# A change to a kernel

A Trainium2 kernel in raw Bass. Each change is traced through the code before it is run; then its result is given, and at the end why.

## The inputs

From the reference program:

~~~python
D_MODEL = 2048
BATCH = 1
SEQ = 512
DEPTH = 1
DEC_BATCH = 8
DEC_SEQ = 16
PAST_LEN = 512
CHUNK = 64
CONV_DIM = 1024
CONV_WIDTH = 31
DN_HEADS = 8
DN_DK = 128
DN_DV = 128
DN_KEY = DN_HEADS * DN_DK
DN_VAL = DN_HEADS * DN_DV
DN_CONV_WIDTH = 4
DN_CONV_CH = 2 * DN_KEY + DN_VAL
N_BRANCH = 2
PEER_HEADS = 8
PEER_QDIM = 256
PEER_HALF = PEER_QDIM // 2
N_KEYS = 128
N_EXPERTS = N_KEYS * N_KEYS
PEER_TOPK = 16
PEER_BLOCK = 64
EPS = 1e-6
IN_SPLITS = (2 * CONV_DIM, DN_CONV_CH, DN_HEADS, DN_HEADS, DN_VAL, N_BRANCH * D_MODEL)
IN_DIM = sum(IN_SPLITS)
kernel_name = 'streaming_conv_gdn_peer'
_drawn_inputs = setup_inputs
def setup_inputs(seed: int = 0) -> dict:
    key = jax.random.key(seed)
    ks = jax.random.split(key, 32)
    f32 = jnp.float32
    def nrm(k, shape, s):
        return jax.random.normal(k, shape, f32) * s
    L = DEPTH
    dt = jnp.exp(jax.random.uniform(ks[13], (L, DN_HEADS), f32, np.log(1e-3), np.log(1e-1)))
    return {
        'x_prompt': nrm(ks[0], (BATCH, SEQ, D_MODEL), 1.0),
        'x_sample': nrm(ks[1], (DEC_BATCH, DEC_SEQ, D_MODEL), 1.0),
        'state_conformer_conv': nrm(ks[2], (L, DEC_BATCH, CONV_WIDTH - 1, CONV_DIM), 0.5),
        'state_delta_conv': nrm(ks[3], (L, DEC_BATCH, DN_CONV_WIDTH - 1, DN_CONV_CH), 1.0),
        'state_delta': nrm(ks[4], (L, DEC_BATCH, DN_HEADS, DN_DK, DN_DV), 0.1),
        'norm_mix_g': 1.0 + nrm(ks[5], (L, D_MODEL), 0.02),
        'w_in': nrm(ks[6], (L, D_MODEL, IN_DIM), D_MODEL ** -0.5),
        'conv_dw_w': nrm(ks[7], (L, CONV_WIDTH, CONV_DIM), CONV_WIDTH ** -0.5),
        'conv_dw_b': nrm(ks[8], (L, CONV_DIM), 0.02),
        'conv_ln_g': 1.0 + nrm(ks[9], (L, CONV_DIM), 0.02),
        'conv_ln_b': nrm(ks[10], (L, CONV_DIM), 0.02),
        'conv_pw2': nrm(ks[11], (L, CONV_DIM, D_MODEL), CONV_DIM ** -0.5),
        'dn_conv_w': nrm(ks[12], (L, DN_CONV_WIDTH, DN_CONV_CH), DN_CONV_WIDTH ** -0.5),
        'dn_a_log': jnp.log(jax.random.uniform(ks[14], (L, DN_HEADS), f32, 1.0, 16.0)),
        'dn_dt_bias': dt + jnp.log(-jnp.expm1(-dt)),
        'dn_norm_g': 1.0 + nrm(ks[15], (L, DN_DV), 0.02),
        'dn_w_o': nrm(ks[16], (L, DN_VAL, D_MODEL), DN_VAL ** -0.5),
        'w_out': nrm(ks[17], (L, D_MODEL, D_MODEL), D_MODEL ** -0.5),
        'norm_ffn_g': 1.0 + nrm(ks[18], (L, D_MODEL), 0.02),
        'peer_w_q': nrm(ks[19], (L, D_MODEL, PEER_HEADS * PEER_QDIM), D_MODEL ** -0.5),
        'peer_sub_keys': nrm(ks[20], (L, PEER_HEADS, 2, N_KEYS, PEER_HALF), PEER_HALF ** -0.5),
        'peer_u': nrm(ks[21], (L, N_EXPERTS, D_MODEL), D_MODEL ** -0.5),
        'peer_v': nrm(ks[22], (L, N_EXPERTS, D_MODEL), 0.5),
        'norm_final_g': 1.0 + nrm(ks[23], (D_MODEL,), 0.02),
    }
def setup_inputs(seed=0):
    import zlib
    import numpy as np
    out = dict(_drawn_inputs(seed))
    spreads = {}
    factors = {'conv_ln_b': 8.201,
     'dn_norm_g': 9.749,
     'norm_final_g': 23.699,
     'conv_dw_b': 2.795,
     'conv_ln_g': 3.432,
     'norm_ffn_g': 2.727}
    for name, (base, spread) in spreads.items():
        noise = np.random.default_rng([zlib.crc32(name.encode()), seed]).standard_normal(out[name].shape)
        drawn = base * np.exp(spread * noise) if base else spread * noise
        out[name] = __import__('jax').numpy.asarray(drawn.astype(out[name].dtype))
    for name, factor in factors.items():
        out[name] = (out[name] * factor).astype(out[name].dtype)
    return out
~~~

## The kernel

This version passes the check below. Parts that the changes do not touch are left out, as marked.

~~~python
from contextlib import ExitStack
import concourse.bass as bass
from concourse import mybir
P = 128
D = 2048
NP_TOK = 512
NB, NT = 8, 16
T = NP_TOK + NB * NT
TILES = T // P
PT = NP_TOK // P
KD = D // P
CONV = 1024
# ... lines 13 to 17 left out
TOPK = 16
NK = 128
# ... lines 20 to 24 left out
OCW = 256
# ... lines 26 to 35 left out
for _n, _w in (("mix_g", KD), ("conv_w", NC * CW), ("conv_b", NC), ("ln_g", NC), ("ln_b", NC),
# ... lines 37 to 42 left out
KINDS = ("q", "k", "v", "gate", "glu")
QPAD = NP_TOK + DCW - 1 + NB * (NT + DCW - 1)
CPAD = NP_TOK + CW - 1 + NB * (NT + CW - 1)
QLEN = QPAD - (DCW - 1)
CLEN = CPAD - (CW - 1)
DT = 3
TD = DT * P
# ... lines 50 to 56 stand in the diff
GRP = SLOTS * GT // CHUNKS
GTOK = 48
SELW = (3 * DT + 2 * GT) * SLOTS
UW = 2 * UNIT
GB = 8
HT = T // 2
GLN, GTILE = 8, 6
NGU = H + 2 * KD
RAWMOVE = 2 * len(KINDS) * NC + 2 * GLN + 2
def build(nc, x_prompt, x_sample, consts, params, conv_prefix, dconv_prefix, state_in, w_ba, w_first, w_units,
          keys, ffn_g, final_g, peer_u, peer_v, u_units, v_units,
          y_prompt, y_sample, conv_new_p, dconv_new_p, state_new_p, conv_new_s, dconv_new_s, state_new_s):
    with ExitStack() as ctx:
        first = ctx.enter_context(ExitStack())
        def sb(name, shape, dt=F32):
            return first.enter_context(nc.sbuf_tensor(name, shape, dt))
        dram = {n: nc.dram_tensor(n, shape, F32, kind="Internal").ap() for n, shape in (
            ("gates_T", (2 * KD, P, T)), ("qkv_dram", (3, P, H * T)), ("conv_dram", (P, NC * T)),
            ("x1_spill", (P, TILES * D)), ("xg_spill", (P, GT, D)), ("gates_dram", (CHUNKS, TD // GTOK, P, ET * GTOK)))}
        gates_T, qkv_dram, conv_dram, x1_spill, xg_spill, gates_dram = (
            dram[n] for n in ("gates_T", "qkv_dram", "conv_dram", "x1_spill", "xg_spill", "gates_dram"))
        first_sems = []
        def sem(name):
            first_sems.append(first.enter_context(nc.semaphore(name)))
# ... lines 81 to 87 stand in the diff
            xhi, xlo = (later.enter_context(nc.sbuf_tensor(n, [P, KD, TD], F32R)) for n in ("xhi", "xlo"))
        CT, QT, VT, KT, XHI, XLO, TM = 0, 5120, 10240, 15360, 20480, 30720, 40960
        HW = 8 * P
        RING = 5
        with ExitStack() as later:
            later.enter_context(nc.sbuf_tensor("first_below_vt", [P, VT], F32))
            hi5, lo5 = (later.enter_context(nc.sbuf_tensor(n, [P, RING, HW], F32R)) for n in ("hi5", "lo5"))
            xhi1, xlo1 = (later.enter_context(nc.sbuf_tensor(n, [P, KD, T], F32R)) for n in ("xhi1", "xlo1"))
        with ExitStack() as later:
            later.enter_context(nc.sbuf_tensor("first_below_kt", [P, KT], F32))
            hi2, lo2 = (later.enter_context(nc.sbuf_tensor(n, [P, 2, HW], F32R)) for n in ("hi2", "lo2"))
        with ExitStack() as later:
            ohi, clo, olo, chi = (later.enter_context(nc.sbuf_tensor(n, [P, 8, T], F32R)) for n in ("ohi", "clo", "olo", "chi"))
        KEEP = 20480
        keep = ctx.enter_context(nc.sbuf_tensor("keep", [P, KEEP], F32))
        ps = [ctx.enter_context(nc.psum_tensor(f"ps{i}", [P, 1024], F32)) for i in range(4)]
# ... lines 104 to 169 left out
        CACC = [CPB + CPAD, CPB + 2 * CPAD]
# ... lines 171 to 178 left out
        evac["gate"] = sem("evac_gate")
# ... lines 180 to 183 left out
        prefix_done["c"], cstate_out = (ctx.enter_context(nc.semaphore(n)) for n in ("prefix_done_c", "cstate_out"))
# ... lines 185 to 232 left out
        def _(sp):
# ... lines 234 to 241 left out
            for t in range(TILES):
                src = x_prompt[t * P:(t + 1) * P, :] if t < PT else x_sample
                sp.dma_start(xin[:, t, :], src).then_inc(ld_x[t], 16)
                if t == 0:
                    sp.dma_start(cst[:], consts).then_inc(ld_par, 16)
                    sp.dma_start(par[:], params).then_inc(ld_par, 16)
# ... lines 248 to 352 left out
            sp.wait_ge(gate_st, 16 * 2 * KD)
            sp.wait_ge(out_done, 32)
        @block.tensor
        def _(pe):
# ... lines 357 to 431 left out
            pe.wait_ge(evac["gate"], NC)
# ... lines 433 to 449 left out
            def delta(t, streams, w, tot, gates):
# ... lines 451 to 461 left out
                for g in range(2):
                    pe.matmul(ps[1][:, g * 512:(g + 1) * 512], ones, at(SLOT[3] + g * 512, 512), start=True, stop=True).then_inc(dd["rows"], 1)
# ... lines 464 to 473 left out
                for g in range(2):
                    pe.matmul(ps[1][:, g * 512:(g + 1) * 512], ones, at(SLOT[8] + g * 512, 512), start=True, stop=True).then_inc(dd["rows"], 1)
# ... lines 476 to 575 left out
        def _(act):
# ... lines 577 to 765 left out
            def delta(t, streams, w, tot, s, hi):
# ... lines 767 to 781 left out
                def xc(l):
                    for g in range(2):
# ... lines 784 to 788 left out
                        act.activation(xb[:, 4 * g:4 * g + 4, :], ps8(1)[:, 4 * g:4 * g + 4, :], ACT.Copy).then_inc(dd["xc"], 1)
# ... lines 790 to 796 left out
                def dlc():
                    w(dd["dl"], tot(1, 1))
                    act.activation(atl, ps8(3), ACT.Copy).then_inc(dd["dlc"], 1)
# ... lines 800 to 887 left out
        def _(v):
# ... lines 889 to 910 left out
            def low_x(n):
# ... lines 912 to 914 left out
                v.tensor_tensor(xlo1[:, k8, cols], xraw[t % 2][:, k8, :], xhi1[:, k8, cols].bitcast(F32), ALU.subtract).then_inc(x_lo, 1)
            def low(n, place, wait):
                wait(hi_done, n + 1)
                v.tensor_tensor(lo_w(place), raw_w(place), hi_w(place).bitcast(F32), ALU.subtract).then_inc(lo_done, 1)
# ... lines 919 to 957 left out
            def iteration(c, wait, more):
# ... lines 959 to 999 left out
                wait(evac["gate"], c + 1)
# ... lines 1001 to 1034 left out
                a0, a1 = (at(o, CPAD) for o in CACC)
# ... lines 1036 to 1044 left out
            v.tensor_tensor(cT, cT, mean, ALU.subtract).then_inc(ln_cent, 1)
# ... lines 1046 to 1052 left out
            def delta(t, streams, w, tot, gsrc, bsrc, lk, cols):
# ... lines 1054 to 1089 left out
                for l in range(lev):
# ... lines 1091 to 1097 left out
                    for g in range(2):
                        hs = slice(4 * g, 4 * g + 4)
                        if l < lev - 1:
# ... lines 1101 to 1103 left out
                            v.tensor_tensor(tb[:, hs, :], tb[:, hs, :], ps8(2)[:, hs, :], ALU.subtract).then_inc(dd["t"], 1)
# ... lines 1105 to 1109 left out
                        v.tensor_tensor(ttb[:, hs, :], ttb[:, hs, :], ps8(3)[:, hs, :], ALU.subtract).then_inc(dd["tt"], 1)
# ... lines 1111 to 1118 left out
                v.tensor_tensor(vc, vc, tb, ALU.subtract).then_inc(dd["r2"], 1)
# ... lines 1120 to 1171 left out
        def _(pool):
            def low(n):
# ... lines 1174 to 1176 left out
                pool.tensor_tensor(lo_w(n), raw_w(n), hi_w(n).bitcast(F32), ALU.subtract).then_inc(lo_done, 1)
# ... lines 1178 to 1209 left out
        class Stage:
            def __init__(self, name):
                self.name, self.mem, self.sems = name, ctx.enter_context(ExitStack()), []
                self.pace = {e: self.sem(f"pace_{e}") for e in ("sp", "act", "pe", "dve", "pool")}
                self.run = ctx.enter_context(ExitStack())
            def sb(self, name, shape, dt=F32):
                return self.mem.enter_context(nc.sbuf_tensor(f"{self.name}_{name}", shape, dt))
            def sem(self, name):
                self.sems.append(self.mem.enter_context(nc.semaphore(f"{self.name}_{name}")))
# ... lines 1219 to 1245 left out
                        sp.sem_clear(s)
        clear_semaphores(first_sems)
        first.close()
        def piece(a, k):
# ... lines 1250 to 1256 stand in the diff
        ring = [at(KT + i * D, UW) for i in range(2)]
        nsm = st.sb("nsm", [P, 4, TILES])
        iota_i, iota16 = st.sb("iota_i", [P, TOPK], mybir.dt.int32), st.sb("iota16", [P, TOPK])
        with ExitStack() as early:
            mhi, mlo = (early.enter_context(nc.sbuf_tensor(f"d_{n}", [P, KD, T], F32R)) for n in ("mhi", "mlo"))
            whi, wlo = (early.enter_context(nc.sbuf_tensor(f"d_{n}", [P, 2, UW], F32R)) for n in ("whi", "wlo"))
        of, cz = oT, at(MRING - 2 * KD * T + 8 * T, 8, T)
        mraw = [at(MRING + r * HW, HW) for r in range(2)]
        gin, mrow = at(MRING + 2 * HW, 2, T), at(MRING + 2 * HW + 2 * T, T)
        x1 = at(CT, TILES, D)
        gain, junk = (at(VT + i * D, D) for i in range(2))
        spans = [[VT + D, KT], [KT + 2 * UW, KEEP], [D * DT, VT]]
# ... lines 1269 to 1284 left out
        gate, ex = area(TILES, TOPK), area(TILES, TOPK)
# ... lines 1286 to 1329 left out
        def _(sp, st=st):
# ... lines 1331 to 1334 left out
            def gates(n):
                for j in range(2):
                    sp.dma_start(gin[:, j, :], gates_T[bass.ds(n + j * KD, 1)].rearrange("a p n -> p (a n)")).then_inc(gin_ld, 16)
# ... lines 1338 to 1370 left out
            for t in range(TILES):
                sp.wait_ge(wo_add, TILES * (NOC - 1) + t + 1 + TILES)
                sp.dma_start(x1_spill[:, t * D:(t + 1) * D], x1[:, t, :]).then_inc(x1_out[t], 16)
# ... lines 1374 to 1383 left out
        def _(pe, st=st):
            def merge_half(m, n, r, j, pieces=None):
                slot = m % 2 if type(m) is int else j
# ... lines 1387 to 1487 left out
            def query(i, r, first):
# ... lines 1489 to 1498 left out
                query_rows(r, TCOLS, 0, KD, True).then_inc(q_mm, 1)
# ... lines 1500 to 1507 left out
            query_rows(0, TCOLS[1:], 0, KD, True).then_inc(q_mm, 1)
# ... lines 1509 to 1514 left out
        def _(act, st=st):
            def merged(n):
                st.count(act, "act", mg_out, n + 1)
                act.activation(mhi[:, bass.ds(n, 1), :].rearrange("p a t -> p (a t)"), mrow, ACT.Copy).then_inc(m_hi, 1)
            def weight(m, r):
# ... lines 1520 to 1523 left out
                act.activation(whi[:, r, :], ring[r], ACT.Copy).then_inc(w_hi, 1)
            def merge_weight(m, j, ld):
# ... lines 1526 to 1528 left out
                act.activation(wlo[:, j, 0:HW], mraw[j], ACT.Copy).then_inc(mw_hi, 1)
            def split(dst, src, i, s):
                act.activation(dst[:, 2 * i:2 * i + 2, :], src[:, 2 * i:2 * i + 2, :], ACT.Copy).then_inc(s, 1)
# ... lines 1532 to 1553 left out
            def square(t):
# ... lines 1555 to 1557 left out
                act.activation(nsm[:, 2, t:t + 1], nsm[:, 0, t:t + 1], ACT.Sqrt, bias=nsm[:, 1, 0:1], scale=1.0 / D).then_inc(n_root, 1)
            def high_rows(t):
                for half in range(2):
                    act.wait_ge(n_tr, 2 * t + half + 1)
                    act.activation(rows_of(mhi, t, half), ps8(TR_BANK[2 * t + half]), ACT.Copy).then_inc(n_hi, 1)
            def query_weight(j, r):
# ... lines 1564 to 1568 left out
                act.activation(whi[:, r, :], ring[r], ACT.Copy).then_inc(w_hi, 1)
# ... lines 1570 to 1585 left out
            def exponent(h):
                st.count(act, "act", sel_pre, h + 1)
                act.activation(ex.rearrange("p t k -> p (t k)"), gate.rearrange("p t k -> p (t k)"), ACT.Exp).then_inc(sel_exp, 1)
            def scored(i, r, more):
                j = 2 * i + r
                st.count(act, "act", q_mm, j + 1)
                act.activation(qh.rearrange("p (a b) -> p a b", a=2), halves(ps[r][:]), ACT.Copy).then_inc(q_evac, 1)
# ... lines 1593 to 1596 left out
                act.activation(sc[r].rearrange("p a b -> p (a b)"), ps[2 + r][:, 0:T], ACT.Copy).then_inc(s_evac, 1)
# ... lines 1598 to 1609 left out
        def _(v, st=st):
            v.memset(nsm[:, 0, :], 0.0).then_inc(eps_set, 1)
            v.memset(nsm[:, 1, :], EPS).then_inc(eps_set, 1)
            def split_low(lo, src, hi, i, s_hi, s_lo):
                v.wait_ge(s_hi, i + 1)
                part = slice(2 * i, 2 * i + 2)
                v.tensor_tensor(lo[:, part, :], src[:, part, :], hi[:, part, :].bitcast(F32), ALU.subtract).then_inc(s_lo, 1)
# ... lines 1617 to 1621 left out
            def merge(n, r, halves_done):
# ... lines 1623 to 1631 left out
                lo, hi = (w[:, bass.ds(n, 1), :].rearrange("p a t -> p (a t)") for w in (mlo, mhi))
                v.tensor_tensor(lo, mrow, hi.bitcast(F32), ALU.subtract).then_inc(m_lo, 1)
# ... lines 1634 to 1641 left out
            def add(oc, t):
                st.count(v, "dve", wo_mm, oc * TILES + t + 1)
                part = x1[:, t, bass.ds(oc * OCW, OCW)]
                v.tensor_tensor(part, part, oc_bank(t), ALU.add).then_inc(wo_add, 1)
# ... lines 1646 to 1655 left out
            def low_rows(t):
                for half in range(2):
                    v.wait_ge(n_hi, 2 * t + half + 1)
                    v.tensor_tensor(rows_of(mlo, t, half), ps8(TR_BANK[2 * t + half]), rows_of(mhi, t, half).bitcast(F32), ALU.subtract).then_inc(n_lo, 1)
# ... lines 1660 to 1669 left out
            v.memset(gate, 0.0).then_inc(sel_pre, 1)
# ... lines 1671 to 1726 left out
            def shifts():
                v.tensor_tensor(gate, stf, stf[:, :, 0:1].to_broadcast([P, TILES, TOPK]), ALU.subtract).then_inc(sel_pre, 1)
# ... lines 1729 to 1860 left out
            v.tensor_copy(xlo[:, 0:XC // 2, :], mlo[:, 0:XC // 2, 0:TD]).then_inc(selected, 1)
        @block.gpsimd
        def _(pool, st=st):
# ... lines 1864 to 1866 left out
            with pool.Fori(0, MN) as n:
                for j in range(2):
                    st.count(pool, "pool", mw_hi, n * 2 + (j + 1))
                    pool.tensor_tensor(wlo[:, j, HW:2 * HW], mraw[j], wlo[:, j, 0:HW].bitcast(F32), ALU.subtract).then_inc(mw_lo, 1)
            pool.wait_ge(half_mm, MH)
            with pool.Fori(0, EN // 2) as i:
                for r in range(2):
                    st.count(pool, "pool", w_hi, 2 * i + r + 1)
                    st.count(pool, "pool", w_done, 2 * i + r + 1)
                    pool.tensor_tensor(wlo[:, r, :], ring[r], whi[:, r, :].bitcast(F32), ALU.subtract).then_inc(w_lo, 1)
            with pool.Fori(0, QN // 2) as i:
                for r in range(2):
                    st.count(pool, "pool", w_hi, 2 * i + (EN + r + 1))
                    for part in range(4):
                        cols = slice(part * UW // 4, (part + 1) * UW // 4)
                        ins = pool.tensor_tensor(wlo[:, r, cols], ring[r][:, cols], whi[:, r, cols].bitcast(F32), ALU.subtract)
                    ins.then_inc(w_lo, 1)
        st.end()
        def sb2(name, shape, dt=F32):
            return ctx.enter_context(nc.sbuf_tensor(name, shape, dt))
# ... lines 1887 to 1894 stand in the diff
        chosen2 = sel[:, 0:3 * DT * SLOTS].rearrange("p (a s) -> p a s", s=SLOTS)
# ... lines 1896 to 1901 stand in the diff
            for d in dims:
                n *= d
            w = work[:, off:off + n]
# ... lines 1905 to 1907 left out
        ROWS, RAW = KD * TD, KD * TD + 4 * D
        accT = wk(0, KD, TD)
        urow = [wk(ROWS + i * D, D) for i in range(2)]
# ... lines 1911 to 1916 stand in the diff
        PRE = 4
        pre = [rows2[:, i * UNIT:(i + 1) * UNIT] for i in range(PRE)]
# ... lines 1919 to 1925 stand in the diff
        pace2 = {e: sem2(f"pace2_{e}") for e in ("sp", "act", "pe", "dve", "pool")}
        def wait_count(eng, name, s, v):
            eng.wait_ge(s, v)
            eng.sem_inc(pace2[name], 1)
# ... lines 1930 to 1937 left out
        gelu_done, a_done, v_add, zeroed = (sem2(n) for n in ("gelu_done", "a_done", "v_add", "zeroed"))
        a_mul, a_hi, vhi_done, vlo_done = (sem2(n) for n in ("a_mul", "a_hi", "vhi_done", "vlo_done"))
# ... lines 1940 to 1944 left out
        vlast, vl_ld, f_gain = vraw + uraw, [sem2(f"vl_ld{i}") for i in range(4)], sem2("f_gain")
        f_eps, f_tr, f_add, f_ld, f_ready, f_sq, f_root, f_rs, f_y, f_out = (
            sem2("f_" + n) for n in ("eps", "tr", "add", "ld", "ready", "sq", "root", "rs", "y", "out"))
        NBB = GTOK // GB
        NGG = TD // GTOK
# ... lines 1950 to 1953 left out
        HALVES = NGG // 2
        LAST = CHUNKS - 1
        def is_first(c):
            return type(c) is int and c == 1
# ... lines 1958 to 1975 left out
        FIN_ORDER = [DT, *range(DT), DT + 1]
        @block2.sync
        def _(sp):
# ... lines 1979 to 1983 left out
            def gate_load(c):
                sp.dma_start(gbuf[:], gates_dram[bass.ds(c, 1)].rearrange("a n j x -> j (a n) x")).then_inc(gt_ld, 16)
# ... lines 1986 to 1988 left out
            for n in range(NGG):
# ... lines 1990 to 1992 left out
                if n == HALVES:
                    sp.wait_ge(g_out[0], 16 * (HALVES // 2))
                sp.dma_start(gates_dram[:, n].rearrange("c j x -> j c x"), stage[n % 2].rearrange("p (c e) t -> p c (e t)", e=ET)).then_inc(g_out[n % 2], 16)
                if n == HALVES:
                    sp.wait_ge(g_out[1], 16 * (HALVES // 2))
                    sp.dma_start(gbuf[:, 0:HALVES, :], gates_dram[0, 0:HALVES].rearrange("n j x -> j n x")).then_inc(g0_ld, 16)
            def phase(c, par, ut, vt, has_u):
                if is_first(c):
# ... lines 2001 to 2004 left out
                    sp.wait_ge(a_mul, SPLIT)
# ... lines 2006 to 2009 left out
                    sp.dma_start(rows2[:, 0:GT * D], x1_spill[:, DT * D:]).then_inc(x1g_ld, 16)
                elif has_u:
                    for j in range(NU):
                        wait_count(sp, "sp", lo_done, c * NU + j + 1)
                        sp.dma_start(uraw[j % 2], u_units[bass.ds(c * NU + j, 1)].rearrange("a p n -> p (a n)")).then_inc(un_ld[j % 2], 16)
                        if j == 2:
                            wait_count(sp, "sp", a_mul, c * SPLIT)
# ... lines 2017 to 2020 left out
            sp.wait_ge(v_mm, LAST * KD + 2 * 5 + 4)
            sp.dma_start(fin_dense.rearrange("p t d -> p (t d)"), x1_spill[:, 0:DT * D]).then_inc(f_ld, 16)
# ... lines 2023 to 2028 left out
        def _(pe):
# ... lines 2030 to 2044 left out
            def first_table(n, r, tile, bank, quarters=range(4)):
                half = r
                out = ps[0][:, bank * 512:bank * 512 + TD]
                if 0 in quarters:
                    wait_count(pe, "pe", hi_done, n + 1)
                    if half == 0:
                        wait_count(pe, "pe", gelu_done, tile + 1)
                h3, l3 = (w[:, r, :].rearrange("p (k c) -> p k c", k=8) for w in (whi, wlo))
                for quarter in quarters:
                    for m in range(6 * quarter, 6 * quarter + 6):
# ... lines 2055 to 2057 left out
                        else:
# ... lines 2059 to 2061 left out
                            mmi = pe.matmul(out, l3[:, k, :], xhi[:, 8 * half + k, :], start=False, stop=half == 1 and k == 7)
                if 3 in quarters:
                    mmi.then_inc(unit_free, 1)
# ... lines 2065 to 2072 left out
            def phase(c, par, ut, vt, has_u):
                for j in range(NU):
                    if has_u:
                        first_table(c * NU + j, j % 2, c * ET + j // 2, j // 2 % 2)
                    w4 = (vraw[j % 2] if has_u else vlast[j % 4]).rearrange("p (d e c) -> p d e c", d=2, e=ET)
                    if has_u:
# ... lines 2079 to 2081 left out
                    for q in range(2):
                        d = 2 * j + q
                        out = ps[1 + (d % 4) // 2][:, (d % 2) * 512:(d % 2) * 512 + TD]
                        wait_count(pe, "pe", v_add, c * KD + (d + 1 - KD))
# ... lines 2086 to 2102 stand in the diff
            for t in range(DT):
                for half in range(2):
                    n = 2 * t + half
                    if n >= 4:
# ... lines 2107 to 2111 left out
        def _(act):
            act.sem_inc(g_evac, 2)
            act.sem_inc(gelu_done, 2)
# ... lines 2115 to 2121 left out
            def high_pre(m):
                act.wait_ge(pre_ld[m % PRE], 16 * (m // PRE) + 16)
                act.wait_ge(unit_free, m + 1)
                act.activation(whi[:, m % 2, :], pre[m % PRE], ACT.Copy).then_inc(hi_done, 1)
            def second_table(n, r):
                act.dma_start(vraw[r], v_units[bass.ds(n, 1)].rearrange("a p n -> p (a n)")).then_inc(vn_ld[r], 16)
# ... lines 2128 to 2130 left out
            for n in range(NGG):
                if n >= 2:
                    act.wait_ge(g_out[n % 2], 16 * (n // 2))
                if n >= HALVES + 2:
                    act.wait_ge(g_mul, n - HALVES - 1)
                for b in range(NBB):
# ... lines 2137 to 2143 left out
                    act.activation(stage[n % 2][:, :, b * GB:(b + 1) * GB],
                                   ps[2 + q % 2][:].rearrange("p (b i) -> p i b", b=GB), ACT.Copy).then_inc(g_evac, 1)
                    unit = q // 4 - 1
                    if q % 4 == 0 and 0 <= unit < NU:
                        if unit + 2 < NU:
                            high_pre(unit + 2)
# ... lines 2150 to 2156 stand in the diff
                wait_count(act, "act", un_ld[r], ld)
                wait_count(act, "act", unit_free, n + 1)
                act.activation(whi[:, r, :], uraw[r], ACT.Copy).then_inc(hi_done, 1)
            def gelu_tile(n, r):
                wait_count(act, "act", unit_free, n * 2 + 4)
                wait_count(act, "act", a_done, n + 1)
# ... lines 2163 to 2169 stand in the diff
                if last is None:
                    wait_count(act, "act", vn_ld[r], ld)
# ... lines 2172 to 2181 stand in the diff
                act.activation(act_w[:], hid[:], ACT.Gelu_apprx_tanh).then_inc(ggelu, 1)
            def root(i):
                act.wait_ge(f_ready, i + 1)
                act.activation(fin_junk, fin_rows(FIN_ORDER[i]), ACT.Square, accum_out=fin_small[:, 0, i:i + 1]).then_inc(f_sq, 1)
                act.wait_ge(f_sq, i + 1)
                act.activation(fin_small[:, 1, i:i + 1], fin_small[:, 0, i:i + 1], ACT.Sqrt, bias=fin_eps[:, 0:1], scale=1.0 / D).then_inc(f_root, 1)
            def phase(c, par, ut, vt, has_u):
                first = is_first(c)
                for j in range(NU):
                    if not has_u and j == 4:
# ... lines 2192 to 2204 left out
                    if has_u and not (j == NU - 1 and is_last(c)):
# ... lines 2206 to 2208 left out
                            high(c * NU + (j + 1), (j + 1) % 2, c * (8 * NU) + (16 * ((j + 1) // 2) + 16 - 16 * NU))
                    if j % 2 == 0 and (has_u if j else not first):
                        gelu_tile(c * ET + (j // 2 - 1), (j // 2 + 1) % 2)
                    if j == 0 and vt is not None:
# ... lines 2213 to 2221 stand in the diff
                root(i)
        @block2.vector
        def _(v):
            v.memset(fin_small[:], 0.0)
            v.memset(fin_eps[:], EPS).then_inc(f_eps, 1)
            v.wait_ge(sel_tr, 1)
            for a in range(3):
                v.tensor_copy(selT[:, a, :], ps[a // 2][:, (a % 2) * 512:(a % 2) * 512 + TD]).then_inc(sel_cp, 1)
            v.wait_ge(sel_cp, 3)
            v.sem_inc(a_done, 2)
            v.sem_inc(lo_done, 2)
            v.wait_ge(iota_ready, 2)
            iota_b = iota_k[:].unsqueeze(1).to_broadcast([P, GB, NK])
            def group(q, r):
                tok, early = bass.ds(q * GB, GB), bass.ds(q * GB, GB // 2)
                wait_count(v, "dve", g_mm, q + 1)
                v.tensor_tensor(oneh[r][1][:, 0:GB // 2, :], iota_b[:, 0:GB // 2, :],
                                selT[:, 0, early].unsqueeze(2).to_broadcast([P, GB // 2, NK]), ALU.is_equal).then_inc(oh_row, 1)
                v.tensor_tensor(oneh[r][0], iota_b, selT[:, 1, tok].unsqueeze(2).to_broadcast([P, GB, NK]), ALU.is_equal)
                for b in range(GB // 2, GB):
                    one = bass.ds(q * GB + b, 1)
                    ins = v.tensor_scalar(oneh[r][1][:, b, :], iota_k[:], selT[:, 0, one], selT[:, 2, one], ALU.is_equal, ALU.mult)
                ins.then_inc(oh_key, 1)
            def low_pre(n, slot, r):
# ... lines 2246 to 2252 stand in the diff
                for u in range(4):
                    for g in range(4):
                        group(i * 16 + (u * 4 + g), g % 2)
                        if g == 0:
                            low_pre(i * 4 + u, u, u % 2)
            q = 4 * NU
            for n in range(HALVES, NGG):
                end = min((n + 1) * NBB + (4 if n == HALVES else 2), NQ)
# ... lines 2261 to 2264 left out
                if n == HALVES:
                    v.wait_ge(gelu_done, ET + 2)
                if n < NGG - 1:
                    times_stage(n).then_inc(g_mul, 1)
# ... lines 2269 to 2275 stand in the diff
            v.wait_ge(a_mul, SPLIT)
# ... lines 2277 to 2283 stand in the diff
            v.sem_inc(gcoef, 1)
            v.wait_ge(xg_ld, 16)
# ... lines 2286 to 2304 stand in the diff
                src = ps[1 + (d % 4) // 2][:].rearrange("p (q t) -> p q t", q=2)[:, :, 0:TD]
                if first:
                    v.tensor_copy(accT[:, d:d + 2, :], src).then_inc(v_add, 2)
                else:
# ... lines 2309 to 2322 left out
            def result(i):
                rows = fin_rows(FIN_ORDER[i])
# ... lines 2325 to 2327 left out
                v.scalar_tensor_tensor(rows, rows, fin_small[:, 2, i:i + 1], fin_gain, ALU.mult, ALU.mult).then_inc(f_y, 1)
            def phase(c, par, ut, vt, has_u):
                first = is_first(c)
                for j in range(NU):
                    if not has_u and j == 0:
                        v.wait_ge(v_used, CHUNKS // GT * GRP + 2)
                        v.sem_inc(f_ready, 1)
                    if not has_u and j == NU - 1:
                        v.wait_ge(f_gain, 16)
                        result(0)
                    if has_u and not (j == NU - 1 and is_last(c)):
                        if first and j < NU - 1:
                            low_pre(NU + j + 1, (NU + j + 1) % PRE, (j + 1) % 2)
# ... lines 2341 to 2363 stand in the diff
                        add(c * KD + (2 * j - 2 - KD), (2 * j - 2) % KD, first)
                    if vt is not None:
                        gather_add(c, j, vt)
                if first:
                    v.memset(accT[:, KD - 2:KD, :], 0.0).then_inc(zeroed, 1)
                    v.wait_ge(zeroed, 1)
                    v.wait_ge(x1g_ld, 16)
                if not has_u:
                    add(c * KD - 2, KD - 2, False)
            phases(v, phase)
            def dense(t):
                for half in range(2):
                    v.wait_ge(f_tr, 2 * t + half + 1)
                    rows = fin_dense[:, t, half * 1024:(half + 1) * 1024]
                    v.tensor_tensor(rows, rows, ps[(2 * t + half) % 4][:], ALU.add).then_inc(f_add, 1)
# ... lines 2379 to 2401 left out
        def _(pool):
            pool.iota(iota_i2, pattern=[[1, NK]], base=0, channel_multiplier=0).then_inc(iota_ready, 1)
            pool.wait_ge(iota_ready, 1)
            pool.tensor_copy(iota_k[:], iota_i2).then_inc(iota_ready, 1)
            def index(dst, src, done):
                pool.tensor_copy(dst, gidx_all[:, src]).then_inc(done, 1)
            def rows(dst, table, cur, ld):
                pool.indirect_dma_start(out=dst, out_offset=None, in_=table,
                                        in_offset=bass.IndirectOffsetOnAxis(ap=cur, axis=0)).then_inc(ld, 16)
            QG = GRP // 2
            def phase(c, par, ut, vt, has_u):
                first = is_first(c)
                last = type(c) is int and c == CHUNKS
# ... lines 2415 to 2474 left out
    tp, to = tiles(a["conv_pw2"][0]), tiles(a["dn_w_o"][0])
# ... lines 2476 to 2526 left out
~~~

## The check

Each version is built for the chip and then run in the instruction-level simulator with its race detector on. The run must end, and the outputs must be finite and agree with the reference within bounds. A version can fail by a data race, a semaphore race, a deadlock, NaN or inf, wrong values, a read of memory that it has not written, or a refusal by the build. The simulator fills memory that was never written with NaN and refuses most reads of bytes that still belong to an earlier tile.

## Change 1, to the kernel above

~~~diff
--- before.py
+++ after.py
@@ -50,7 +50,7 @@
 GT = TILES - DT
 ET = 4
 CHUNKS = NK // ET
-SPLIT = 2
+SPLIT = 3
 WHOLE = ET - SPLIT
 UNIT = 8 * P
 NU = 2 * ET
@@ -81,7 +81,9 @@
             return first_sems[-1]
         with ExitStack() as later:
             later.enter_context(nc.sbuf_tensor("first_const", [P, P], F32))
-            alo = later.enter_context(nc.sbuf_tensor("alo", [P, 2 * SPLIT, TD], F32R))
+            alo0 = later.enter_context(nc.sbuf_tensor("alo0", [P, SPLIT, TD], F32R))
+            vhi1 = later.enter_context(nc.sbuf_tensor("vhi1", [P, SPLIT * P], F32R))
+            iota_k = later.enter_context(nc.sbuf_tensor("iota_k", [P, NK], F32))
         cst = ctx.enter_context(nc.sbuf_tensor("cst", [P, NCONST, P], F32))
         par = ctx.enter_context(nc.sbuf_tensor("par", [P, PW], F32))
         with ExitStack() as later:
@@ -1250,7 +1252,7 @@
             n = a.shape[1] // 4
             return a[:, k * n:(k + 1) * n, :]
         with ExitStack() as later:
-            vlo = later.enter_context(nc.sbuf_tensor("vlo", [P, 2, 2 * SPLIT * P], F32R))
+            alo1 = later.enter_context(nc.sbuf_tensor("alo1", [P, SPLIT, TD], F32R))
         sel = ctx.enter_context(nc.sbuf_tensor("sel", [P, SELW], F32))
         st = Stage("d")
         MN, EN, QN = KD, 2 * NOC, HP
@@ -1887,8 +1889,15 @@
         def sem2(name):
             return ctx.enter_context(nc.semaphore(name))
         whi, wlo = sb2("whi", [P, 2, UNIT], F32R), sb2("wlo", [P, 2, UNIT], F32R)
+        with ExitStack() as later:
+            later.enter_context(nc.sbuf_tensor("a_gap", [P, WHOLE, TD], F32))
+            a0 = later.enter_context(nc.sbuf_tensor("a0", [P, ET, TD], F32))
         aT = sb2("aT", [P, 2 * WHOLE, TD])
-        ahi, vhi = sb2("ahi", [P, 2 * SPLIT, TD], F32R), sb2("vhi", [P, 2, 2 * SPLIT * P], F32R)
+        ahi_all, vhi0 = sb2("ahi", [P, 2 * SPLIT, TD], F32R), sb2("vhi", [P, 3, SPLIT * P], F32R)
+        aT = [aT[:, (1 - i) * WHOLE:(2 - i) * WHOLE, :] for i in range(2)]
+        ahi = [ahi_all[:, (1 - i) * SPLIT:(2 - i) * SPLIT, :] for i in range(2)]
+        alo = [alo0, alo1]
+        vhi = [[vhi0[:, 0, :], vhi0[:, 1, :]], [vhi0[:, 2, :], vhi1[:]]]
         rows2 = keep[:, 2 * KD * TD:2 * KD * TD + 2 * GT * D]
         x1g = rows2[:, 0:GT * D].rearrange("p (t d) -> p t d", t=GT)
         xg = rows2[:, GT * D:2 * GT * D].rearrange("p (t d) -> p t d", t=GT)
@@ -1896,6 +1905,8 @@
         gidx2 = sel[:, 3 * DT * SLOTS:(3 * DT + GT) * SLOTS].rearrange("p (a s) -> p a s", s=SLOTS).bitcast(U32)
         ggate2 = sel[:, (3 * DT + GT) * SLOTS:].rearrange("p (a s) -> p a s", s=SLOTS)
         gbuf, hbuf = sb2("gbuf", [P, TD // GTOK, ET * GTOK]), sb2("hbuf", [P, 2, TD])
+        with ExitStack() as later:
+            workr = later.enter_context(nc.sbuf_tensor("workr", [P, KD * TD + 4 * D + 4 * UNIT], F32R))
         work = sb2("work", [P, KD * TD + 4 * D + 4 * UNIT])
         def wk(off, *dims):
             n = 1
@@ -1911,6 +1922,7 @@
         vrow = [wk(ROWS + (2 + i) * D, D) for i in range(2)]
         uraw = [wk(RAW + i * UNIT, UNIT) for i in range(2)]
         vraw = [wk(RAW + (2 + i) * UNIT, UNIT) for i in range(2)]
+        vlo = [workr[:, RAW + i * UNIT:RAW + (i + 1) * UNIT].rearrange("p (d e c) -> p d e c", d=2, e=ET)[:, :, WHOLE:, :] for i in (2, 3, 0, 1)]
         stage = [wk(0, NK, GTOK), wk(ROWS + D, NK, GTOK)]
         oneh = [[wk(RAW + (2 * (1 - i) + q) * GB * NK, GB, NK) for q in range(2)] for i in range(2)]
         selT = wk(ROWS, 3, TD)
@@ -1919,7 +1931,7 @@
         fin_dense = keep[:, 0:DT * D].rearrange("p (t d) -> p t d", t=DT)
         fin_gain, fin_junk = keep[:, DT * D:(DT + 1) * D], keep[:, (DT + 1) * D:(DT + 2) * D]
         fin_eps = sb2("fin_eps", [P, 1])
-        iota_i2, iota_k = hbuf[:, 0, 0:NK].bitcast(mybir.dt.int32), sb2("iota_k", [P, NK])
+        iota_i2 = hbuf[:, 0, 0:NK].bitcast(mybir.dt.int32)
         cur_u, cur_v = sb2("cur_u", [P, 2, GRP // 2], U32), sb2("cur_v", [P, 2, GRP // 2], U32)
         hid, act_w, act_w2 = (sb2(n, [P, GRP]) for n in ("hid", "act_w", "act_w2"))
         fin_small = sb2("fin_small", [P, 3, TILES])
@@ -2086,17 +2098,17 @@
                         for e in range(WHOLE):
                             if d == 0:
                                 wait_count(pe, "pe", a_done, c * ET + (e + 3 - ET))
-                            pe.matmul(out, w4[:, q, e, :], aT[:, (1 - par) * WHOLE + e, :], start=e == 0, stop=False)
-                        if q == 0:
-                            wait_count(pe, "pe", vlo_done, c * NU + (j + 1 - NU))
+                            pe.matmul(out, w4[:, q, e, :], (a0 if is_first(c) else aT[1 - par])[:, e, :], start=e == 0, stop=False)
+                        wait_count(pe, "pe", vlo_done, c * (2 * NU) + (2 * j + q + 1 - 2 * NU))
                         for e in range(SPLIT):
                             if d == 0:
                                 wait_count(pe, "pe", a_done, c * ET + (WHOLE + e + 3 - ET))
-                            vh, vl = (w[:, j % 2, (q * SPLIT + e) * P:(q * SPLIT + e + 1) * P] for w in (vhi, vlo))
-                            at_e = (1 - par) * SPLIT + e
-                            pe.matmul(out, vh, ahi[:, at_e, :], start=False, stop=False)
-                            pe.matmul(out, vh, alo[:, at_e, :], start=False, stop=False)
-                            mmi = pe.matmul(out, vl, ahi[:, at_e, :], start=False, stop=e == SPLIT - 1)
+                            vh = vhi[j % 2][q][:, e * P:(e + 1) * P]
+                            vl = vlo[j % 2 if has_u else j % 4][:, q, e, :]
+                            a_h, a_l = ahi[1 - par][:, e, :], alo[1 - par][:, e, :]
+                            pe.matmul(out, vh, a_h, start=False, stop=False)
+                            pe.matmul(out, vh, a_l, start=False, stop=False)
+                            mmi = pe.matmul(out, vl, a_h, start=False, stop=e == SPLIT - 1)
                         mmi.then_inc(v_mm, 1)
             phases(pe, phase)
             pe.wait_ge(v_add, CHUNKS * KD + 4)
@@ -2150,7 +2162,7 @@
                         if unit % 2:
                             e = unit // 2
                             act.wait_ge(unit_free, 2 * e + 4)
-                            act.activation(aT[:, e, :], ps[0][:, e % 2 * 512:e % 2 * 512 + TD], ACT.Gelu_apprx_tanh).then_inc(gelu_done, 1)
+                            act.activation(a0[:, e, :], ps[0][:, e % 2 * 512:e % 2 * 512 + TD], ACT.Gelu_apprx_tanh).then_inc(gelu_done, 1)
                     if q == 4 * NU + 3:
                         high_pre(NU)
             def high(n, r, ld):
@@ -2163,7 +2175,7 @@
                 act.activation(hbuf[:, r, :], ps[0][:, r * 512:r * 512 + TD], ACT.Gelu_apprx_tanh).then_inc(gelu_done, 1)
             for e in range(SPLIT):
                 act.wait_ge(a_mul, SPLIT)
-                act.activation(ahi[:, e, :], aT[:, WHOLE + e, :], ACT.Copy).then_inc(a_hi, 1)
+                act.activation(ahi[0][:, e, :], a0[:, WHOLE + e, :], ACT.Copy).then_inc(a_hi, 1)
             def last_table(j):
                 act.dma_start(vlast[j % 4], v_units[LAST * NU + j]).then_inc(vl_ld[j % 4], 16)
             def high_v(n, r, ld, last=None):
@@ -2172,10 +2184,11 @@
                 else:
                     act.wait_ge(vl_ld[last % 4], 16 * (last // 4) + 16)
                 raw = (vraw[r] if last is None else vlast[last % 4]).rearrange("p (d e c) -> p d e c", d=2, e=ET)[:, :, WHOLE:, :]
-                act.activation(vhi[:, r, :].rearrange("p (d e c) -> p d e c", d=2, e=SPLIT), raw, ACT.Copy).then_inc(vhi_done, 1)
-            def high_a(n, r, slot):
+                for d in range(2):
+                    act.activation(vhi[r][d].rearrange("p (e c) -> p e c", e=SPLIT), raw[:, d], ACT.Copy).then_inc(vhi_done, 1)
+            def high_a(n, e, par):
                 wait_count(act, "act", a_mul, n + 1)
-                act.activation(ahi[:, slot, :], hbuf[:, r, :], ACT.Copy).then_inc(a_hi, 1)
+                act.activation(ahi[par][:, e - WHOLE, :], hbuf[:, e % 2, :], ACT.Copy).then_inc(a_hi, 1)
             def gather_gelu(c):
                 wait_count(act, "act", u_used, c * GRP + (2 - GRP))
                 wait_count(act, "act", gcoef, c - 1)
@@ -2213,9 +2226,10 @@
                         gather_gelu(c)
                     high_v(c * NU + (j - NU), j % 2, c * (8 * NU) + (16 * (j // 2) + 16 - 8 * NU), None if has_u else j)
                     if j == 0 and not first:
-                        high_a(c * SPLIT - 1, 1, (1 - par) * SPLIT + 1)
-                    if j == NU - 1 and has_u:
-                        high_a(c * SPLIT, 0, par * SPLIT)
+                        high_a(c * SPLIT - 1, ET - 1, 1 - par)
+                    if j % 2 and j >= 2 * WHOLE + 3 and has_u:
+                        e = (j - 3) // 2
+                        high_a(c * SPLIT + (e - WHOLE), e, par)
             phases(act, phase)
             gather_gelu(CHUNKS + 1)
             for i in range(1, TILES):
@@ -2246,7 +2260,7 @@
                 wait_count(v, "dve", hi_done, n + 1)
                 v.tensor_tensor(wlo[:, r, :], pre[slot], whi[:, r, :].bitcast(F32), ALU.subtract).then_inc(lo_done, 1)
             def times_stage(n):
-                part = aT[:, 0:ET, n * GTOK:(n + 1) * GTOK]
+                part = a0[:, 0:ET, n * GTOK:(n + 1) * GTOK]
                 v.wait_ge(g_evac, (n + 1) * NBB + 2)
                 return v.tensor_tensor(part, part, stage[n % 2][:, 0:ET, :], ALU.mult)
             with v.Fori(0, NU // 4) as i:
@@ -2269,7 +2283,7 @@
                 if n == HALVES + 1:
                     low_pre(NU, NU % PRE, 0)
                 if n == HALVES + 2:
-                    early = aT[:, 0:ET, 0:HALVES * GTOK].rearrange("p e (n t) -> p n e t", n=HALVES)
+                    early = a0[:, 0:ET, 0:HALVES * GTOK].rearrange("p e (n t) -> p n e t", n=HALVES)
                     v.wait_ge(g0_ld, 16)
                     v.tensor_tensor(early, early, gbuf[:, 0:HALVES, :].rearrange("p n (e t) -> p n e t", e=ET), ALU.mult)
             times_stage(NGG - 1).then_inc(a_mul, SPLIT)
@@ -2277,7 +2291,7 @@
             v.sem_inc(a_done, WHOLE)
             for e in range(SPLIT):
                 v.wait_ge(a_hi, e + 1)
-                v.tensor_tensor(alo[:, e, :], aT[:, WHOLE + e, :], ahi[:, e, :].bitcast(F32), ALU.subtract).then_inc(a_done, 1)
+                v.tensor_tensor(alo[0][:, e, :], a0[:, WHOLE + e, :], ahi[0][:, e, :].bitcast(F32), ALU.subtract).then_inc(a_done, 1)
             v.sem_inc(v_add, 4)
             v.sem_inc(u_used, 2)
             v.sem_inc(v_used, 2)
@@ -2286,19 +2300,21 @@
             def low(n, r):
                 wait_count(v, "dve", hi_done, n + 1)
                 v.tensor_tensor(wlo[:, r, :], uraw[r], whi[:, r, :].bitcast(F32), ALU.subtract).then_inc(lo_done, 1)
-            def gate(n, e, slot, ld):
+            def gate(n, e, par, ld):
                 wait_count(v, "dve", gelu_done, n + 3)
                 wait_count(v, "dve", gt_ld, ld)
-                rows, out = (a.rearrange("p (n t) -> p n t", t=GTOK) for a in (hbuf[:, e % 2, :], hbuf[:, e % 2, :] if slot is None else aT[:, slot, :]))
-                v.tensor_tensor(out, rows, gbuf[:, :, e * GTOK:(e + 1) * GTOK], ALU.mult).then_inc(a_mul if slot is None else a_done, 1)
-            def low_a(n, r, slot):
+                rows, out = (a.rearrange("p (n t) -> p n t", t=GTOK) for a in (hbuf[:, e % 2, :], aT[par][:, e, :] if e < WHOLE else hbuf[:, e % 2, :]))
+                v.tensor_tensor(out, rows, gbuf[:, :, e * GTOK:(e + 1) * GTOK], ALU.mult).then_inc(a_done if e < WHOLE else a_mul, 1)
+            def low_a(n, e, par):
                 wait_count(v, "dve", a_hi, n + 1)
-                v.tensor_tensor(alo[:, slot, :], hbuf[:, r, :], ahi[:, slot, :].bitcast(F32), ALU.subtract).then_inc(a_done, 1)
+                v.tensor_tensor(alo[par][:, e - WHOLE, :], hbuf[:, e % 2, :], ahi[par][:, e - WHOLE, :].bitcast(F32), ALU.subtract).then_inc(a_done, 1)
             def low_v(n, r, last=None):
-                wait_count(v, "dve", vhi_done, n + 1)
-                raw = (vraw[r] if last is None else vlast[last % 4]).rearrange("p (d e c) -> p d e c", d=2, e=ET)[:, :, WHOLE:, :]
-                hi, lo = (w[:, r, :].rearrange("p (d e c) -> p d e c", d=2, e=SPLIT) for w in (vhi, vlo))
-                v.tensor_tensor(lo, raw, hi.bitcast(F32), ALU.subtract).then_inc(vlo_done, 1)
+                slot = r if last is None else last % 4
+                raw = vlast[slot].rearrange("p (d e c) -> p d e c", d=2, e=ET)[:, :, WHOLE:, :]
+                for d in range(2):
+                    wait_count(v, "dve", vhi_done, n * 2 + (d + 1))
+                    hi = vhi[r][d].rearrange("p (e c) -> p e c", e=SPLIT)
+                    v.tensor_tensor(vlo[slot][:, d], raw[:, d], hi.bitcast(F32), ALU.subtract).then_inc(vlo_done, 1)
             def add(n, d, first):
                 wait_count(v, "dve", v_mm, n + 6)
                 wait_count(v, "dve", v_add, n + 1)
@@ -2341,23 +2357,24 @@
                         else:
                             low(c * NU + (j + 1), (j + 1) % 2)
                     if j == 0 and not first:
-                        gate(c * ET - 1, ET - 1, None, c * 16 - 16)
+                        gate(c * ET - 1, ET - 1, 1 - par, c * 16 - 16)
                     if j == 0 and vt is not None:
                         gather_coef(c)
                     if j and j % 2 == 0 and has_u:
                         e = j // 2 - 1
                         if e == 0:
                             wait_count(v, "dve", v_mm, c * KD + (4 - KD))
-                        gate(c * ET + e, e, par * WHOLE + e if e < WHOLE else None, c * 16)
+                        gate(c * ET + e, e, par, c * 16)
                     wait_count(v, "dve", u_ld[j % 2], c * (8 * GRP) + (16 * (j // 2) + 16 - 8 * GRP))
                     row = urow[0 if first and j < 3 else j % 2]
                     v.tensor_tensor_reduce(out=row, in0=row, in1=xg[:, ut, :], scale=1.0, scalar=0.0, op0=ALU.mult,
                                            op1=ALU.add, accum_out=hid[:, j:j + 1]).then_inc(u_used, 1)
                     low_v(c * NU + (j - NU), j % 2, None if has_u else j)
                     if j == 0 and not first:
-                        low_a(c * SPLIT - 1, 1, (1 - par) * SPLIT + 1)
-                    if j == NU - 1 and has_u:
-                        low_a(c * SPLIT, 0, par * SPLIT)
+                        low_a(c * SPLIT - 1, ET - 1, 1 - par)
+                    if j % 2 and j >= 2 * WHOLE + 3 and has_u:
+                        e = (j - 3) // 2
+                        low_a(c * SPLIT + (e - WHOLE), e, par)
                     if first and j == 1:
                         v.wait_ge(g_out[0], 16 * (NGG // 2))
                     if j or not first:
~~~

### Trace

1. Hunks in order.
   - `SPLIT` 2→3, so `WHOLE` becomes 1.
   - `alo` becomes `alo0`, with `vhi1` and `iota_k` placed behind it, from column P of `cst` on.
   - `vlo` over `sel` becomes `alo1`.
   - `a0` is a new alias over `aT`/`ahi`. `aT`, `ahi`, `alo`, `vhi` become lists.
   - `workr` is an F32R alias of `work`, and `vlo` becomes four views of it.
   - `iota_k` loses its own tile.
   - PE: new operands, and `vlo_done` counted per q.
   - ACT: prologue into `a0`, `high_v` in two halves, `high_a(n, e, par)`.
   - DVE: the same for `gate`, `low_a`, `low_v` (now in place).
   - Phase loops: `high_a`/`low_a` at odd j from 5.

2. Constants. ET = 4, NU = 8, TD = 384, KD = 16, GT = 2, UNIT = 1024. `hid[:, j:j + 1]` over 8 columns and GRP = SLOTS*GT//CHUNKS fit SLOTS = 128, so `SELW` = 13*128 = 1664.

3. Space. `aT`+`ahi` was 4*384+4*384 = 3072 floats and is now 2*384+6*384 = 3072. `vhi` goes from 1024 to 1152 floats and the separate `iota_k` (128) is gone, so the net is zero. `workr` and `a0` are released before the tiles they overlay are allocated.

4. Does `alo1` reach live parts of `sel`? It has 3*384 = 1152 floats. `gidx2` begins at 3*DT*SLOTS = 1152, so `alo1` covers exactly `chosen2`. Those bytes feed the selection transposes, and DVE passes `v.wait_ge(sel_tr, 1)` long before its first `alo1` write in phase 1. It fits to the byte.

5. The `cst` overlay. `alo0` takes floats 128–1280, `vhi1` 1280–1664, `iota_k` 1664–1792. The old `alo` ended at 128+1536 = 1664, so only `iota_k` covers new ground, in `cst` or at worst `par`. Column 0 is kept. NCONST and block2's constant reads are left out, and no printed block2 line reads `par` or a later `cst` block. Pool writes `iota_k`, and DVE waits `iota_ready` 2 before reading it.

6. Where does `a0` lie? It starts 384 floats after `wlo`. `aT` is 0–768 and `ahi_all` 768–3072, so `a0` is 384–1920. `a0[:, 0]` equals slot 1, which is `aT[0]`. `a0[:, 1:4]` equals `ahi_all[:, 0:3]`, which is `ahi[1]`. The prologue writes `ahi[0]` (1920–3072) from `a0[:, WHOLE + e]`, so source and target are disjoint.

7. Does phase 1 spoil `a0` early? Chunk 0 is in index 0, and the old `at_e = (1 - par) * SPLIT + e` needs 1-par = 0, so par = 1. `aT[1]` is floats 0–384, outside `a0`. `ahi[1]` overlays `a0[:, 1:4]`; its first write is at j = 5 behind `a_mul` ≥ 4, which comes from a DVE gate after the three `alo[0]` subtractions. PE reads only `a0[:, 0]`, under its own name. Phase 2 writes `aT[0]` after `v_mm` ≥ 2*16+(4-16) = 20, beyond all 16 of phase 1. No collision.

8. The a counts. The prologue leaves `a_done` = 2+1+3 = 6 and `a_mul` = 3.
   - Chunk 1: e0 at j=2 raises `a_done` to 7.
   - e1 is gated at j=4 (`a_mul` 4). At j=5 `high_a(3, 1)` waits 4 and `low_a` raises `a_done` to 8.
   - e2 is gated at j=6 (`a_mul` 5) and split at j=7: `a_done` 9.
   - e3 is gated at j=0 of phase 2 (`a_mul` 6). `high_a(2*3-1)` waits 6: `a_done` 10.
   - PE in phase 2 waits 8+(0+3-4) = 7 for e0 and 10 for e3, which match.
   - Middle trip c=16: e1 waits 16*3+0+1 = 49 in `a_mul`. Chunks 0–15 gave 48, so it is e1's own.
   - Last: phase 32 calls `high_a(95, 3)`, waiting 96 = 32*3.

9. Is `hbuf` reused too early? Tile n waits `a_done` ≥ n+1, and tile n-2's completion makes n+1. e3 into `hbuf[1]` needs e1, done at j=5; the next e0 into `hbuf[0]` needs e2, done at j=7; the next e1 needs e3, done at j=0. Each precedes the gelu in program order, so there is no cycle.

10. Deadlock at j=5? ACT runs `high_v(5)`, then waits `a_mul` from DVE's j=4 gate. That gate needs `gelu_done` from ACT's own j=4, already issued. DVE's `low_a` at j=5 needs `a_hi` from ACT j=5. At j=7 the pattern repeats with the j=6 gate. The waits run forward only.

11. `gbuf` reload: `wait_count(sp, "sp", a_mul, c * SPLIT)` at c=2 is 6, met by chunk 1's e3, the last gate reading `gbuf`. The e0 gate is earlier in the same strict FIFO (as the Trainium skill's PSUM page calls the VectorE queue), and e3's own inputs depend on later gelus. This holds with three split tiles.

12. Ownership of `ahi[par]`/`alo[par]`: both were last read by PE in phase c-1. DVE's e0 gate in phase c waits `v_mm` into phase c, and e1's `a_mul` follows it, so ACT's write at j=5 is ordered after those reads. For e3 the target's readers lie one phase further back.

13. In-place `vlo`. `vlo[0..3]` are RAW+2, +3, +0, +1 units, which are `vraw[0]`, `vraw[1]`, `uraw[0]`, `uraw[1]`, the same order as `vlast = vraw + uraw`. With has_u, `slot = r`, and PE uses `j % 2`; in the last phase both use `j % 4`. DVE subtracts only after `vhi_done` ≥ 2n+d+1, so ACT has read that half. ACT may still read half 1 (floats 640–1024) while DVE writes half 0 (128–512): disjoint. PE's fp32 operand is e=0, floats 0–128 and 512–640, untouched.

14. Input and output of the in-place subtract have identical patterns [P, 3, 128]. The overlap trouble on the Trainium skill's VectorE page concerns single-source 2x_2P with shifted overlap; this is `tensor_tensor` with exact overlap.

15. Counts: PE waits `vlo_done` ≥ 16c+(2j+q+1-16). For c=1, j=0, q=1 that is 2, and for j=7, q=1 it is 16, one per half from DVE. Last, c=32: 512. No printed waiter still uses the old per-unit count.

16. Is `vraw` or `vhi` refilled before PE finishes? `v_mm` rises after the split matmuls, so a load gated on it also protects `vlo`. The lines issuing `second_table` and `last_table` are left out. The raw e=0 columns already required such a wait, and `vhi` depended on it in the same way, so the obligation is unchanged.

17. Legality. All split operands come from F32R tiles (`alo0`, `alo1`, `ahi`, `vhi0`, `vhi1`, `workr`), written as F32R by ACT or DVE. Bytes of `work` read through `work` come fresh from a DMA; those PE reads through `workr` were written by `low_v`.

18. No fault closes on the printed lines. The riskiest access is `low_v` overwriting `vraw` in place, closed by `wait_count(v, "dve", vhi_done, n * 2 + (d + 1))` together with disjoint e columns. The remaining risk lies in the omitted load waits and the `cst`/`par` extent. The forecast is a pass.

Verdict before the run: it passes the check (chance of passing: 77 in 100).

### Result

The version passed the check. It also gave the right result on a Trainium2 chip.

## Why change 1 passed

A near version read memory that it had not written, or went out of bounds:

~~~text
RuntimeError: Attempt to read data for sbuf tensor aT (id: 50) accessed memory that's potentially conflicting with
  - a0 (line 1894, 
~~~

From that version to this one:

~~~diff
--- before.py
+++ after.py
@@ -2099,5 +2099,5 @@
                             if d == 0:
                                 wait_count(pe, "pe", a_done, c * ET + (e + 3 - ET))
-                            pe.matmul(out, w4[:, q, e, :], aT[1 - par][:, e, :], start=e == 0, stop=False)
+                            pe.matmul(out, w4[:, q, e, :], (a0 if is_first(c) else aT[1 - par])[:, e, :], start=e == 0, stop=False)
                         wait_count(pe, "pe", vlo_done, c * (2 * NU) + (2 * j + q + 1 - 2 * NU))
                         for e in range(SPLIT):
~~~

`aT` and `a0` are two tensors over one piece of SBUF. Counted in floats from the start of `aT`, the new `aT` covers 0 to 768 and `a0` covers 384 to 1920. So `a0[:, 0]` is the byte range of `aT[0]`, since `aT[0]` is the old index 1.

Chunk 0 is written only as `a0`: the gelu into `a0[:, e, :]`, then the multiplications in `times_stage` and `early`. Phase 1, with `par` 1, must consume it. For the one tile that is not split, PE does so through `(a0 if is_first(c) else aT[1 - par])[:, e, :]`. Later phases read `aT`, which `gate` has rewritten under that name.

The near version read `aT[1 - par][:, e, :]` in phase 1 too. Its message is a refused read of `aT` "potentially conflicting with" `a0`. The address was the same, but the bytes belonged to the other tensor. The rule is in the stated check: most reads of bytes that still belong to an earlier tile are refused; the message shows it applied. The near version's behaviour on a chip: not run.

The values also survive long enough: `aT[1]`, written in phase 1, lies at 0 to 384, and `aT[0]` is rewritten only after the phase 2 wait on `v_mm` of 20.

The trace in hindsight. The forecast was right. Step 7 decided it: it counted the ranges and saw that PE reads `a0[:, 0]` "under its own name", the very line in which the near version differs. Step 18 named the in-place `low_v` as riskiest; the near run shows the `a0` read was at least as exposed.

Step 17 is false in "Bytes of `work` read through `work` come fresh from a DMA": `accT = wk(0, KD, TD)` is written by `v.tensor_copy(accT[:, d:d + 2, :], src)`, and `stage` and `oneh` are written by ACT and DVE. It holds for table bytes loaded into `vraw` and `uraw`.

Step 12 is false in "waits `v_mm` into phase c", and step 7 in "beyond all 16". The last `add` has n = 510 and waits `v_mm` ≥ n + 6 = 516, while the phases give only 32*16 = 512, so `v_mm` must start at 4. The e0 wait `c * KD + (4 - KD)` is therefore met exactly when phase c-1 ends. That still orders the writes after the reads, so both conclusions stand.

The recounted numbers in steps 3, 4, 6, 8, 13 and 15 agree. Steps 5 and 16 rested on left-out lines; the pass settles both for the check.

To carry over. When a change lays a second tensor over bytes that other code reads under the first name, check for each read which name last wrote those bytes, first loop trip included. Equal addresses do not satisfy this checker.
